# A change to a kernel

A Trainium2 kernel in raw Bass. Each change is traced through the code before it is run; then its result is given, and at the end why.

## The inputs

From the reference program:

~~~python
D_MODEL = 1024
BATCH = 1
SEQ = 256
DEPTH = 1
CHUNK = 64
Q_BLOCK = 128
SSM_WIDTH = D_MODEL // 2
SSM_GROUP = 16
SSM_GROUPS = SSM_WIDTH // SSM_GROUP
SSM_STATE = 64
ATT_HEADS = 4
ATT_SUB_DIM = 64
ATT_V_DIM = 2 * ATT_SUB_DIM
ATT_QK_WIDTH = ATT_HEADS * 2 * ATT_SUB_DIM
ATT_V_WIDTH = ATT_HEADS * ATT_V_DIM
IN_WIDTH = SSM_WIDTH + 2 * ATT_QK_WIDTH + ATT_V_WIDTH + 2 * D_MODEL
N_EXPERTS = 32
TOP_K = 4
D_EXPERT = D_MODEL
SWIGLU_ALPHA = 1.702
SWIGLU_LIMIT = 7.0
MOE_BLOCK = 256
RMS_EPS = 1e-6
kernel_name = "hybrid_s5_diffattn_moe_block"
~~~

The reference program's inputs, by name, type and shape:

~~~text
x: float32 [1, 256, 1024]
norm1_g: float32 [1, 1024]
w_in: float32 [1, 1024, 4096]
b_gate: float32 [1, 2048]
ssm_a_re: float32 [1, 32, 64]
ssm_a_im: float32 [1, 32, 64]
ssm_log_dt: float32 [1, 32]
ssm_b_re: float32 [1, 32, 64, 16]
ssm_b_im: float32 [1, 32, 64, 16]
ssm_c_re: float32 [1, 32, 16, 64]
ssm_c_im: float32 [1, 32, 16, 64]
ssm_d: float32 [1, 512]
ssm_w_glu: float32 [1, 512, 512]
ssm_b_glu: float32 [1, 512]
q_norm_g: float32 [1, 64]
k_norm_g: float32 [1, 64]
lambda_q1: float32 [1, 64]
lambda_k1: float32 [1, 64]
lambda_q2: float32 [1, 64]
lambda_k2: float32 [1, 64]
subln_g: float32 [1, 128]
w_proj_ssm: float32 [1, 512, 1024]
w_proj_att: float32 [1, 512, 1024]
w_out: float32 [1, 1024, 1024]
norm2_g: float32 [1, 1024]
w_router: float32 [1, 1024, 32]
b_router: float32 [1, 32]
w_up: float32 [1, 32, 1024, 2048]
b_up: float32 [1, 32, 2048]
w_down: float32 [1, 32, 1024, 1024]
b_down: float32 [1, 32, 1024]
~~~

## The kernel

This version passes the check below. Parts that the changes do not touch are left out, as marked.

~~~python
import math
from contextlib import ExitStack
import concourse.bass as bass
from concourse import mybir
ALU = mybir.AluOpType
ACT = mybir.ActivationFunctionType
F32 = mybir.dt.float32
I32 = mybir.dt.int32
U32 = mybir.dt.uint32
AX = mybir.AxisListType.X
P = 128
D = 1024
TOK = 256
TT = TOK // P
KT = D // P
G, PS, H = 32, 64, 16
GG = G // 2
S = G * H
L = P // H
NC = TOK // L
# ... lines 21 to 23 left out
CHUNK = 64
E, TOPK = 32, 4
SLOTS = 64
EXTRA = TOK * TOPK // (SLOTS + 1)
# ... lines 28 to 37 left out
LC = 3 * E
RING = 3
SEMS = """diag scale_ps ident a_in c_in b_in vec_in d_in lam_in dve_step pool_step x_sq x_var x_rs xn xT_ps xT dt aT_in
 aT_ps cT_ps trig sincos win_t cp_ready u_sb dram_out u_back q_sq v_sb qk_var qk_rs qk_tm wT_ps wT_sb
 kk_ps kk_sb kk_d m_zero m_in cp_zero U_ps U_sb st_ps st_sb sT_ps s_prev y_ps y_sb yT_ps gelu_sq
 gelu_w gelu_s yT glu_ps glu_s yg gate_sb qkT_ps qkT kz_fill score smax prob lam_e lam_n wt w_ps
# ... lines 44 to 50 stand in the diff
        KB = 256
        arena = ctx.enter_context(nc.sbuf_tensor("arena", [P, 207 * KB], F32))
        u_dram = nc.dram_tensor("u_scratch", (TOK, S), F32, kind="Internal").ap()
        table_dram = nc.dram_tensor("table_scratch", (P, 3), I32, kind="Internal").ap()
        def at(kb, *dims):
            n = 1
            for d in dims:
                n *= d
            o = int(kb * KB)
            v = arena[:, o:o + n]
            names = "abcd"[:len(dims)]
            if len(dims) > 1:
                v = v.rearrange(f"p ({' '.join(names)}) -> p {' '.join(names)}",
                                **{k: d for k, d in zip(names, dims)})
            return v
        UT, DT = KT // 2, KT // 4
        SHARED = UT - 2
        ORDER = (SHARED, *range(SHARED), SHARED + 1)
        ORDER_0 = tuple(range(UT))
        up_w = [[at(16 * j, 2, 2, D) for j in range(UT)] for _ in range(2)]
        up_w[1][SHARED:] = [at(kb, 2, 2, D) for kb in (104, 160)]
# ... lines 72 to 86 left out
        wg = at(68, 4, 4, P)
        u_tm = at(92, TT, S)
        S_sb = at(92, 4, 2, P)
        hx = at(96, TT, D)
# ... lines 91 to 93 left out
        oT = at(104, HEADS, TOK)
        o2 = at(108, HEADS, TOK)
        xnT = at(112, KT, TOK)
        xT = at(84, KT, TOK)
        diag = at(194, TT, P)
        x_scale = at(195, TOK)
        stream = [at(120 + 8 * i, 8, PIECE) for i in range(RING)]
        last_piece = at(112, 8, PIECE)
        gates = at(144, 16, TOK)
# ... lines 103 to 106 left out
        yg = at(160, 4, TOK)
        ge1, ge2 = at(160, L, 4, NC), at(164, L, 4, NC)
        o_rs = at(164, HEADS, TOK)
# ... lines 110 to 116 stand in the diff
        wTs = at(194, 2, 2, P)
        cTr, cTi = at(188, GG, H), at(189, GG, H)
        Pr, Pi = at(190, GG, 9), at(190.75, GG, 9)
# ... lines 120 to 125 left out
        yT = at(196, 4, TOK)
        ident = at(200, P)
        ones = at(200.5, P)
        ltri = at(201, P)
        iota = at(201.5, 5 * SLOTS)
        tq = at(202.75, TOK)
        tk = at(203.75, TOK)
        e0 = at(204.75, SLOTS)
# ... lines 134 to 145 left out
        g1 = sm(0, KT)
# ... lines 147 to 165 left out
        warm = sm(288, 1)
        hv = sm(454, TT)
        hrs = sm(456, TT)
        g2 = sm(458, KT)
        g2_rows = sm(466, KT)
# ... lines 171 to 175 left out
        hT = at(176, KT, TOK)
        bup = at(156, 2, 512)
        bdn = [at(142, 512), at(144, 512)]
        xg = at(192, KT, SLOTS)
        glu_t = at(136, 4 * P)
        lin_t = at(138, 4 * P)
        act_s = lin_t
        sig_t = at(140, 4 * P)
        actT = at(142, 4, 2, SLOTS)
        y_s = at(144, 4 * P)
# ... lines 186 to 193 stand in the diff
        gw_k = at(148, TT, E, TOPK)
        lg = at(152, TT, E)
        top_v = at(152.25, TT, 8)
# ... lines 197 to 199 left out
        rank = at(153.5, TT, E)
        cnt = at(153.75, E)
        ovf = at(153.875, E)
        ovt = at(154, E)
        cum = at(154.125, E)
# ... lines 205 to 211 stand in the diff
        table_i = at(152.75, 4).bitcast(I32)
        B = [ctx.enter_context(nc.psum_tensor(f"bank{i}", [P, 512], F32)) for i in range(8)]
        s = {n: ctx.enter_context(nc.semaphore(n)) for n in SEMS}
# ... lines 215 to 217 left out
        up_in = [[ctx.enter_context(nc.semaphore(f"up{i}_in")) for i in range(UT)]] * 2
        up_in[1] = up_in[0][:SHARED] + [ctx.enter_context(nc.semaphore(f"up{i}_in_odd")) for i in range(SHARED, UT)]
        dn_in = [[ctx.enter_context(nc.semaphore(f"dn{i}_in_{parity}")) for i in range(DT)]
                 for parity in ("even", "odd")]
        piece_used = ctx.enter_context(nc.semaphore("piece_used"))
        bup_in = [ctx.enter_context(nc.semaphore(f"bup_in_{parity}")) for parity in ("even", "odd")]
# ... lines 224 to 254 left out
        w_up, w_dn, b_up = a["w_up"][0], a["w_down"][0], a["b_up"][0]
# ... lines 256 to 260 left out
        def _(sp):
            def load_up_tile(b, e, parity, j):
                sp.dma_start(up_w[parity][j],
                             w_up[bass.ds(e, 1), 2 * P * j:2 * P * (j + 1), :]
                             .rearrange("o (p r) (h n) -> p (o r) h n", r=2, h=2)).then_inc(up_in[parity][j], 16)
            def load_dn(b, e, parity, j):
                sp.dma_start(dn_w[parity][j],
                             w_dn[bass.ds(e, 1), 4 * P * j:4 * P * (j + 1), :]
                             .rearrange("o (p r) n -> p (o r) n", p=P)).then_inc(dn_in[parity][j], 16)
            for t in range(TT):
                sp.dma_start(hx[:, t, :], a["x"][0, P * t:P * t + P, :]).then_inc(x_in[t], 16)
            sp.dma_start(g1, a["norm1_g"][0].rearrange("(k p) -> p k", p=P),
                         allow_slow_non_contiguous=True).then_inc(s["g1_in"], 16)
            for src, o in ((a["ssm_a_re"], 0), (a["ssm_a_im"], 1)):
                sp.dma_start(natA[0:GG, o, :], src[0].rearrange("(g t) p -> g (t p)", t=2))\
                  .then_inc(s["a_in"], 16)
            sp.dma_start(dts[0:GG], a["ssm_log_dt"][0].rearrange("(g t) -> g t", t=2))\
# ... lines 278 to 280 left out
            for i in (*range(21), PIECES - 1, *range(21, PIECES - 1)):
                if i == 12:
                    sp.wait_ge(s["m_zero"], 1)
                    sp.wait_ge(s["kk_d"], 1)
                    for t in range(L):
                        for q in range(4):
                            sp.dma_start(MM[H * t:H * t + H, 8 * q:8 * q + 8, H * t:P],
                                         KK[32 * q:32 * q + H].rearrange("p i t n -> p (i t) n")[:, :, 0:P - H * t])\
                                .then_inc(s["m_in"], 16)
                if i == PIECES - 1:
                    sp.wait_ge(piece_used, 16)
                elif i >= RING:
                    sp.wait_ge(piece_used, i - RING + 1)
                arrived = last_in if i == PIECES - 1 else slot_in[i % RING]
                for dst, src in piece(i):
                    sp.dma_start(dst, src).then_inc(arrived, 16)
                if i == 0:
                    for n, half in enumerate((a["ssm_c_re"], a["ssm_c_im"])):
                        for dup in range(2):
                            sp.dma_start(c_sb[:, n, :, dup, :],
                                         half[0].rearrange("g h p -> (g h) p").rearrange("(i q) p -> q i p", q=P))\
                              .then_inc(s["c_in"], 16)
                if i == 3:
                    for n, name in enumerate(("lambda_q1", "lambda_k1", "lambda_q2", "lambda_k2")):
                        sp.dma_start(lamrow[:, n, :], a[name][0:1, :].to_broadcast([P, SUB]))\
                          .then_inc(s["lam_in"], 16)
                if i == 4:
                    skip = a["ssm_d"][0:1, :].rearrange("o (i q n) -> o q i n", i=4, q=4)
                    for q in range(4):
                        sp.dma_start(dB[32 * q:32 * q + 32].rearrange("p i t h -> p i (t h)"),
                                     skip[:, q].to_broadcast([32, 4, 2 * H])).then_inc(s["d_in"], 16)
                if i == 5:
                    sp.dma_start(bgate, a["b_gate"][0].rearrange("(n p) -> p n", p=P),
                                 allow_slow_non_contiguous=True).then_inc(s["vec_in"], 16)
                    sp.dma_start(subg, a["subln_g"][0].rearrange("(p o) -> p o", o=1)).then_inc(s["vec_in"], 16)
                if i == 6:
                    for t in range(4):
                        sp.dma_start(bglu[32 * t:32 * t + 32],
                                     a["ssm_b_glu"][0][P * t:P * t + P].rearrange("(q r) -> r q", q=4),
                                     allow_slow_non_contiguous=True).then_inc(s["vec_in"], 16)
                if i == 7:
                    for t in range(2):
                        for dst, name in ((qg, "q_norm_g"), (kg, "k_norm_g")):
                            sp.dma_start(dst[64 * t:64 * t + 64], a[name][0].rearrange("(p o) -> p o", o=1))\
                              .then_inc(s["vec_in"], 16)
                if i == 16:
                    sp.wait_ge(s["y_ps"], 1)
                    sp.wait_ge(s["yT_ps"], 2)
                for k in ups_after.get(i, ()):
                    load_up_tile(0, 0, 0, k)
                for j in downs_after.get(i, ()):
                    load_dn(0, 0, 0, j)
            def load_bias(e, parity):
                v = b_up[bass.ds(e, 1), :].rearrange("o (h n c) -> o n h c", h=2, n=2)
# ... lines 335 to 347 stand in the diff
                sp.wait_ge(s["bup_used"], b)
                load_bias(following, 1 - parity)
            def load_up(b, e, parity, order=ORDER):
                for k in range(SHARED):
                    sp.wait_ge(s["up_used"], UT * b - UT + order.index(k) + 1)
                    load_up_tile(b, e, parity, k)
            def load_ahead(b, e, parity):
                sp.wait_ge(s["up_used"], UT * b - UT)
                for k in range(SHARED, UT):
                    load_up_tile(b, e, parity, k)
            def load_downs(b, e, parity):
                for j in range(DT):
                    sp.wait_ge(s["dn_used"], DT * b - 2 * DT + j + 1)
                    load_dn(b, e, parity, j)
# ... lines 362 to 368 stand in the diff
            load_downs(2, 2, 0)
            sp.wait_ge(s["table_in"], 16)
            fourth_last = sp.value_load(table_row[0:1, 2:3], min_val=E - 4, max_val=E + EXTRA - 3)
            last_b = fourth_last + 3
            with sp.Fori(2, TURN, 2) as b:
                this, after, later = expert_of(b), expert_of(b + 1), expert_of(b + 2)
                after_up = expert_of(b + 1)
                load_next_bias(b, after, 0)
                load_up(b, this, 0)
# ... lines 378 to 380 left out
                load_up(b + 1, after_up, 1)
# ... lines 382 to 384 left out
            load_up(TURN, expert_of(TURN), 0)
            load_ahead(TURN + 1, expert_of(TURN + 1), 1)
            with sp.Fori(TURN + 1, last_b, 2) as b:
                this, after, later = expert_of(b), expert_of(b + 1), expert_of(b + 2)
                after_up = expert_of(b + 1)
                load_next_bias(b, after, 1)
                load_up(b, this, 1)
                load_downs(b, this, 1)
                load_ahead(b + 1, after, 0)
                load_next_bias(b + 1, later, 0)
                load_up(b + 1, after_up, 0)
# ... lines 396 to 398 left out
            load_up(last_b, last, 1)
            load_downs(last_b, last, 1)
            for t in range(TT):
                for n in range(2):
                    sp.wait_ge(s["fin"], 2 * t + n + 1)
                    sp.dma_start(out[0, P * t:P * t + P, 512 * n:512 * n + 512],
                                 hx[:, t, 512 * n:512 * n + 512]).then_inc(s["fin_out"], 16)
            sp.wait_ge(s["fin_out"], 64)
        @block.gpsimd
        def _(pool):
            steps = [0]
            def link(ins):
                steps[0] += 1
                ins.then_inc(s["pool_step"], 1)
                pool.wait_ge(s["pool_step"], steps[0])
            pool.memset(warm, 0.0).then_inc(s["warm"], 1)
            pool.wait_ge(s["warm"], 1)
            pool.memset(ones, 1.0)
            link(pool.memset(ident, 0.0))
            pool.affine_select(out=ident, in_=ident, compare_op=ALU.not_equal, fill=1.0, base=0,
                               pattern=[[-1, P]], channel_multiplier=1).then_inc(s["ident"], 1)
            pool.memset(ltri, 1.0)
# ... lines 421 to 423 left out
            link(pool.affine_select(out=ltri, in_=ltri, compare_op=ALU.is_gt, fill=0.0, base=0,
                                    pattern=[[1, P]], channel_multiplier=-1))
            for half in range(2):
                lo = 64 * half
                for row in range(2):
                    q0, k0 = P * row, P * row + CHUNK
                    pool.affine_select(out=tq[lo:lo + 64, q0:q0 + CHUNK], in_=tq[lo:lo + 64, q0:q0 + CHUNK],
                                       compare_op=ALU.not_equal, fill=1.0, base=-row,
                                       pattern=[[0, CHUNK]], channel_multiplier=1)
                    last = pool.affine_select(out=tk[lo:lo + 64, k0:k0 + CHUNK],
                                              in_=tk[lo:lo + 64, k0:k0 + CHUNK],
                                              compare_op=ALU.not_equal, fill=-BIG, base=-row,
                                              pattern=[[0, CHUNK]], channel_multiplier=1)
                link(last)
# ... lines 438 to 444 stand in the diff
            pool.memset(CR[0:64, :, 1, :], 0.0)
            link(pool.memset(CI[0:64, :, 1, :], 0.0))
            pool.memset(CR[64:P, :, 0, :], 0.0)
# ... lines 448 to 451 left out
            for t in range(TT):
                for half in range(2):
                    o = (slice(None), slice(4 * half, 4 * half + 4), slice(P * t, P * t + P))
                    pool.tensor_tensor(xnT[o], xT[o],
                                       x_scale[:, P * t:P * t + P].unsqueeze(1).to_broadcast([P, 4, P]), ALU.mult)\
# ... lines 457 to 468 left out
            for t, lo in ((0, 64), (1, 0)):
                pool.tensor_copy(qz[lo:lo + 64, t], tq[lo:lo + 64].unsqueeze(1).to_broadcast([64, HEADS, TOK]))
                pool.tensor_copy(kz[lo:lo + 64, t], tk[lo:lo + 64].unsqueeze(1).to_broadcast([64, HEADS, TOK]))\
# ... lines 472 to 480 stand in the diff
            pool.dma_start(g2, a["norm2_g"][0].rearrange("(k p) -> p k", p=P),
                           allow_slow_non_contiguous=True).then_inc(s["wr_in"], 16)
            pool.dma_start(g2_rows.rearrange("p (j r) -> p j r", r=2),
                           a["norm2_g"][0].rearrange("(j p r) -> p j r", p=P, r=2),
                           allow_slow_non_contiguous=True).then_inc(s["wr_in"], 16)
            pool.wait_ge(s["out_ps"], 4)
# ... lines 487 to 491 left out
            pool.memset(iota[:, 4 * SLOTS:], 4.0 * TOK).then_inc(s["loop_z"], 1)
# ... lines 493 to 498 left out
        def _(pe):
# ... lines 500 to 509 left out
            for t in range(TT):
                pe.wait_ge(x_in[t], 16)
                for half in range(2):
                    transposes([(B[2 * t + half][:, P * k:P * k + P],
                                 hx[:, t, P * (4 * half + k):P * (4 * half + k) + P]) for k in range(4)])\
# ... lines 515 to 530 left out
            pe.matmul(B[7][:, 0:TOK], ones, diag.rearrange("p t n -> p (t n)"), start=True, stop=True)\
# ... lines 532 to 539 left out
            for i in range(2, 8):
                if i == 4:
                    pe.wait_ge(s["cT"], 1)
                for t in range(TT):
                    z_piece(i, xnT, 2 * (i // 2) + t, t)
            def gate_tile(n):
# ... lines 546 to 551 left out
                for k in range(KT):
                    last = pe.matmul(B[n % 2][:, 0:TOK], slot_of(i)[:, k, P * (n % 2):P * (n % 2) + P],
                                     xnT[:, k, :], start=(k == 0), stop=(k == KT - 1))
                last.then_inc(s["gate_ps"] if n % 2 == 0 else piece_used, 1)
# ... lines 556 to 572 left out
            for half in range(2):
                pe.wait_ge(s["wT_sb"], 5 + half)
# ... lines 575 to 608 left out
            def chunk_outputs():
                pe.wait_ge(s["m_in"], 16 * L * 4)
                for slot in range(4):
                    def o(q):
                        return B[6 + slot // 2][32 * q:32 * q + 32, 256 * (slot % 2):256 * (slot % 2) + 256]
                    for n, (prev, cc) in enumerate(((Spr, CR), (Spi, CI))):
                        for q in range(4):
                            i = 4 * slot + q
                            pe.matmul(o(q), prev[:, i, :], cc[:, i, :, H:H + P], start=(n == 0), stop=False,
                                      skip_group_check=True, tile_position=(0, 32 * q))
# ... lines 619 to 650 left out
            def values(u):
# ... lines 652 to 655 left out
                for j in range(t + 1):
                    last = pe.matmul(B[4 + h // 2][:, TOK * (h % 2) + P * t:TOK * (h % 2) + P * t + P],
# ... lines 658 to 660 left out
            def glu():
                pe.wait_ge(s["wg"], 1)
                pe.wait_ge(s["yT"], 2)
                for q2 in range(4):
                    for q in range(4):
                        last = pe.matmul(B[q2 // 2][:, TOK * (q2 % 2):TOK * (q2 % 2) + TOK],
                                         wg[:, q, q2, :],
# ... lines 668 to 687 left out
            for m in range(2):
                pe.wait_ge(s["o_sq"], m + 1)
                pe.matmul(B[2 + m][:, :], ones, o2[:, 2 * m:2 * m + 2, :],
# ... lines 691 to 693 left out
            for n in range(KT):
# ... lines 695 to 698 left out
                if n == 4:
                    pe.wait_ge(s["o_read"], 2)
                for q in range(4):
                    if n == 0 and q % 2 == 0:
                        pe.wait_ge(s["yg"], q // 2 + 1)
                    last = pe.matmul(B[n // 2][:, TOK * (n % 2):TOK * (n % 2) + TOK],
# ... lines 705 to 711 left out
            for n in range(KT):
                if n % 4 == 0:
                    piece_arrived(19 + n // 4)
                for q in range(4):
                    last = pe.matmul(B[4 + n // 2][:, TOK * (n % 2):TOK * (n % 2) + TOK],
# ... lines 717 to 722 left out
            pe.wait_ge(s["mixed"], 4)
            def up_bias(b, parity):
                pe.wait_ge(bup_in[parity], 16 * b + (16 if parity else 32))
                for h in range(2):
                    for n in range(2):
                        r = 64 * n + 32 * parity
                        last = pe.matmul(B[n][64 * h:64 * h + 64, :], e0[r:r + 1, :], bup[r:r + 1, h, :],
                                         start=True, stop=False, skip_group_check=True)
                last.then_inc(s["bup_used"], 1)
            def turn_h(t, half):
                pe.wait_ge(s["h"], 2 * t + half + 1)
                if t == 1:
                    pe.wait_ge(s["hT"], half + 1)
                transposes([(B[4 + half][:, P * k:P * k + P],
                             hx[:, t, P * (4 * half + k):P * (4 * half + k) + P]) for k in range(4)])\
                    .then_inc(s["hT_ps"], 1)
            def logits(t, half):
                pe.wait_ge(s["wr_g"], 1)
                pe.wait_ge(s["hT"], 2 * t + half + 1)
                for k in range(4 * half, 4 * half + 4):
                    last = pe.matmul(B[6 + t][:, 0:LC], hT[:, k, P * t:P * t + P], wr[:, k, :],
# ... lines 744 to 749 stand in the diff
                    c = i - 21
                    for k in range(4):
                        last = pe.matmul(B[2 * t + c // 2][:, :], mixT[:, 4 * (c % 2) + k, P * t:P * t + P],
                                         halves(i)[:, k, :], start=(c % 2 == 0 and k == 0),
                                         stop=(c % 2 == 1 and k == 3))
                    if c % 2 == 1:
                        last.then_inc(s["out_ps"], 1)
                    if t == 1 and c == 0:
                        turn_h(0, 0)
                        turn_h(0, 1)
                    elif t == 1 and c == 1:
                        logits(0, 0)
# ... lines 762 to 778 stand in the diff
                                         hx[:, t, 512 * n:512 * n + 512], start=(t == 0), stop=(t == TT - 1),
# ... lines 780 to 786 stand in the diff
                for t in range(TT):
                    for n in range(2):
                        r = slice(64 * n, 64 * n + 64)
                        product = pe.matmul(B[4 + 2 * t + n][:, :], swT[r, t, :], y_s[r, :], start=False,
                                            stop=last, skip_group_check=True)
                        if last:
                            product.then_inc(s["summed"], 1)
            def turn_weights():
                pe.wait_ge(s["gw"], 1)
                transposes([(B[3][0:E, P * t:P * t + P], gw[:, t, :]) for t in range(TT)]).then_inc(s["gT_ps"], 1)
            def weighted_biases():
                pe.wait_ge(s["gT"], 1)
                pe.wait_ge(s["bd_in"], 32)
                for t in range(TT):
                    for n in range(2):
                        last = pe.matmul(B[4 + 2 * t + n][:, :], gwT[:, P * t:P * t + P],
                                         bdn[n], start=True, stop=False,
                                         skip_group_check=True)
# ... lines 805 to 816 stand in the diff
                        for n in range(2):
                            for h in range(2):
                                last = pe.matmul(B[n][64 * h:64 * h + 64, :], xg[:, 2 * j + r, :],
# ... lines 820 to 826 stand in the diff
                    pe.wait_ge(s["ysb"], b)
                    scatter()
                pe.wait_ge(s["dsel"], b + 1)
                transposes([(B[3][:, P * t:P * t + P], selw[:, t, :]) for t in range(TT)])\
                    .then_inc(s["swt_ps"], 1)
                if not last_block:
                    gather(b + 2)
# ... lines 834 to 837 left out
                if not last_block:
                    pe.wait_ge(s["glu_sb"], b + 1)
                    up_bias(b + 1, 1 - parity)
                    turn_rows(b + 2)
                pe.wait_ge(s["aT2"], b + 1)
                for k in range(KT):
                    if k % 4 == 0:
                        pe.wait_ge(dn_in[parity][k // 4], 8 * b + (8 if parity else 16))
                    for n in range(2):
                        last = pe.matmul(B[3][64 * n:64 * n + 64, :], actT[:, k % 4, k // 4, :],
                                         dn_w[parity][k // 4][:, k % 4, 512 * n:512 * n + 512],
# ... lines 849 to 857 stand in the diff
            last_b = fourth_last + 3
            with pe.Fori(1, last_b, 2) as b:
                expert_block(b, 1)
# ... lines 861 to 865 left out
        def _(act):
            act.wait_ge(s["warm"], 1)
            act.activation(warm, warm, ACT.Sqrt)
            for t in range(TT):
                act.wait_ge(x_in[t], 16)
                act.activation(x_junk[:, t, :], hx[:, t, :], ACT.Square, accum_out=xs[:, t:t + 1])\
# ... lines 872 to 880 left out
            act.activation(x_scale, B[7][:, 0:TOK], ACT.Copy).then_inc(s["x_rs"], 1)
# ... lines 882 to 903 left out
            def gate(n):
                if n % 2 == 0:
                    act.wait_ge(s["gate_ps"], n // 2 + 1)
                else:
                    act.wait_ge(piece_used, 9 + n // 2)
                act.activation(gates[:, n, :], B[n % 2][:, 0:TOK],
# ... lines 910 to 947 left out
            def softmax(u):
# ... lines 949 to 952 left out
                for sub in range(2):
                    act.activation(probs(u, sub), B[2 + u % 2][:, TOK * sub:TOK * sub + P * (t + 1)], ACT.Exp,
# ... lines 955 to 963 left out
            def turned_w_glu():
                act.wait_ge(s["y_ps"], 2)
                act.wait_ge(slot_in[16 % RING], 16 * sum(len(piece(j)) for j in range(16 % RING, 17, RING)))
                for q in range(4):
                    last = act.activation(wg[:, q].rearrange("p c (t r) -> p c t r", t=4),
                                          pv(16)[:, q, :].rearrange("p (t c r) -> p c t r", t=4, c=4), ACT.Copy)
                last.then_inc(s["wg"], 1)
# ... lines 971 to 981 left out
            def glu_sigmoid():
                for q in range(4):
# ... lines 984 to 987 left out
                    act.activation(yg[:, q, :], B[q // 2][:, TOK * (q % 2):TOK * (q % 2) + TOK],
# ... lines 989 to 1007 left out
            squares(1)
            glu_sigmoid()
            act.wait_ge(s["o_var"], 1)
# ... lines 1011 to 1017 stand in the diff
                act.activation(hT[:, 4 * half:4 * half + 4, P * t:P * t + P],
                               B[4 + half][:, :].rearrange("p (k n) -> p k n", k=4),
                               ACT.Copy).then_inc(s["hT"], 1)
            def h_scale(t):
                act.wait_ge(s["h_var"], t + 1)
                act.activation(hrs[:, t:t + 1], hv[:, t:t + 1], ACT.Sqrt).then_inc(s["h_rs"], 1)
# ... lines 1024 to 1031 left out
            h_turned(1, 1)
            h_scale(1)
            act.wait_ge(s["top_e"], 1)
            for t in range(TT):
# ... lines 1036 to 1042 stand in the diff
                act.wait_ge(s["glu_sb"], b + 1)
                act.activation(sig_t, glu_t, ACT.Sigmoid, scale=ALPHA).then_inc(s["sig"], 1)
                act.wait_ge(s["swt_ps"], b + 1)
                act.activation(swT.rearrange("p a b -> p (a b)"), B[3][:, 0:2 * P], ACT.Copy)\
                    .then_inc(s["swT"], 1)
                if not last_block:
                    gathered_rows(b + 2)
                act.wait_ge(s["aT2_ps"], b + 1)
                act.activation(actT.rearrange("p a b c -> p (a b c)"), B[3][:, :], ACT.Copy)\
                    .then_inc(s["aT2"], 1)
# ... lines 1053 to 1059 stand in the diff
            last_b = fourth_last + 3
            with act.Fori(1, last_b) as b:
                expert_block(b)
            expert_block(last_b, last_block=True)
        @block.vector
        def _(dve):
            steps = [0]
            def link(ins):
                steps[0] += 1
                ins.then_inc(s["dve_step"], 1)
                dve.wait_ge(s["dve_step"], steps[0])
            TTo, TS, STT = dve.tensor_tensor, dve.tensor_scalar, dve.scalar_tensor_tensor
            def turned(t, half):
                dve.wait_ge(s["xT_ps"], 2 * t + half + 1)
                TTo(xT[:, 4 * half:4 * half + 4, P * t:P * t + P],
                    B[2 * t + half][:, :].rearrange("p (k n) -> p k n", k=4),
                    g1[:, 4 * half:4 * half + 4].unsqueeze(2).to_broadcast([P, 4, P]), ALU.mult)\
                    .then_inc(s["xT"], 1)
            dve.wait_ge(s["g1_in"], 16)
            for t in range(TT):
                for half in range(2):
                    turned(t, half)
                x_rms = xs[:, t:t + 1]
                dve.wait_ge(s["x_sq"], t + 1)
                link(TS(x_rms, x_rms, 1.0 / D, EPS, ALU.mult, ALU.add))
                dve.reciprocal(x_rms, x_rms).then_inc(s["x_var"], 1)
            dve.wait_ge(s["x_rs"], 2)
            for t in range(TT):
                last = TS(diag[:, t, :], ident, xr[:, t:t + 1], None, ALU.mult)
            last.then_inc(s["diag"], 1)
            dve.wait_ge(s["dt"], 1)
            dtb = dts[0:GG].unsqueeze(2).to_broadcast([GG, 2, PS])
# ... lines 1092 to 1099 left out
            link(TS(kk, pa[:, 3, :], 1 / (2 * math.pi), ROUND, ALU.mult, ALU.add))
            link(TS(kk, kk, ROUND, None, ALU.subtract))
            link(STT(r, kk, -TWO_PI_1, pa[:, 3, :], ALU.mult, ALU.add))
            link(STT(r, kk, -TWO_PI_2, r, ALU.mult, ALU.add))
            link(STT(r, kk, -TWO_PI_3, r, ALU.mult, ALU.add))
            link(TS(r, r, 3.1415925, -3.1415925, ALU.min, ALU.max))
            link(TS(rc, r, -1.0, None, ALU.mult))
            link(TTo(rc, rc, r, ALU.max))
            TS(rc, rc, -1.0, math.pi / 2, ALU.mult, ALU.add).then_inc(s["trig"], 1)
# ... lines 1109 to 1113 left out
            last.then_inc(s["cT"], 1)
            dve.wait_ge(s["cT"], 1)
            def cmul(outr, outi, ar, ai, br, bi, shape, room=scratch):
# ... lines 1117 to 1127 left out
                TTo(outr, t[0], t[1], ALU.subtract)
                link(TTo(outi, t[2], t[3], ALU.add))
            def per_pair(v, n):
                return v.unsqueeze(2).to_broadcast([P, GG, n])
# ... lines 1132 to 1147 left out
            link(TS(t2, Pr[:, :, 1], 1.0, None, ALU.subtract))
# ... lines 1149 to 1263 left out
            link(TTo(Spr[:, :, 1:], i0[:, :, w], i2[:, :, w], ALU.subtract))
# ... lines 1265 to 1267 left out
            def row_max(u):
# ... lines 1269 to 1272 left out
                link(dve.tensor_reduce(smx[:, u % 2, :], B[2 + u % 2][:, :].rearrange("p (s k) -> p s k", s=2)
                                       [:, :, 0:P * (t + 1)], AX, ALU.max))
                TS(nmx[:, u % 2, :], smx[:, u % 2, :], -SUB ** -0.5, None, ALU.mult).then_inc(s["smax"], 1)
            def difference(u):
# ... lines 1277 to 1283 left out
                link(TS(wu, probs(u, 1), rinv[:, u % 2, 1:2], None, ALU.mult))
                STT(wu, probs(u, 0), rinv[:, u % 2, 0:1], wu, ALU.mult, ALU.add).then_inc(s["wt"], 1)
# ... lines 1286 to 1290 left out
            for m in range(2):
# ... lines 1292 to 1294 left out
                link(TS(ge1[:, o], ge1[:, o], 0.044715, 1.0, ALU.mult, ALU.add))
# ... lines 1296 to 1308 left out
            for m in range(2):
                dve.wait_ge(s["o_ms"], m + 1)
                TS(o_rs[:, 2 * m:2 * m + 2, :].rearrange("p a b -> p (a b)"), B[2 + m][:, :],
                   1.0 / P, EPS, ALU.mult, ALU.add).then_inc(s["o_read"], 1)
            dve.wait_ge(s["o_read"], 2)
            dve.reciprocal(o_rs, o_rs).then_inc(s["o_var"], 1)
            link(TS(lamv[:, 5:6], subg, 1.0 - LAMBDA_INIT, None, ALU.mult))
            dve.wait_ge(s["o_rs"], 1)
            for m in range(2):
                last = STT(oT[:, 2 * m:2 * m + 2, :].rearrange("p a b -> p (a b)"), B[4 + m][:, :],
# ... lines 1319 to 1322 left out
            mf = mixT.rearrange("p n t -> p (n t)")
# ... lines 1324 to 1330 left out
            for f in range(4):
# ... lines 1332 to 1337 left out
                TTo(mf[:, 512 * f:512 * f + 512], mf[:, 512 * f:512 * f + 512], m, ALU.add)\
                    .then_inc(s["mixed"], 1)
            dve.wait_ge(s["wr_in"], 64)
            TTo(wr[:, :, 0:E], wr[:, :, 0:E], g2.unsqueeze(2).to_broadcast([P, KT, E]), ALU.mult)\
                .then_inc(s["wr_g"], 1)
            def h_add(t, n):
                dve.wait_ge(s["out_ps"], 2 * t + n + 1)
                TTo(hx[:, t, 512 * n:512 * n + 512], hx[:, t, 512 * n:512 * n + 512],
                    B[2 * t + n][:, :], ALU.add).then_inc(s["h"], 1)
            def h_variance(t):
                v = hv[:, t:t + 1]
                dve.wait_ge(s["h_sq"], 2 * t + 2)
                link(TTo(v, xs2[:, t, 0:1], xs2[:, t, 1:2], ALU.add))
                link(TS(v, v, 1.0 / D, EPS, ALU.mult, ALU.add))
                dve.reciprocal(v, v).then_inc(s["h_var"], 1)
            def best_of(t):
                dve.wait_ge(s["lg_ps"], t + 1)
                dve.wait_ge(s["h_rs"], t + 1)
                link(STT(lg[:, t, :], B[6 + t][:, 0:E], hrs[:, t:t + 1], brb, ALU.mult, ALU.add))
# ... lines 1357 to 1383 stand in the diff
                    last = TS(dst[:, t, :].rearrange("p (d n) -> p d n", d=copies),
                              iota[:, bass.ds(first, SLOTS)].unsqueeze(1).to_broadcast([P, copies, SLOTS]),
                              rank[:, t, bass.ds(e, 1)],
                              gw[:, t, bass.ds(e, 1)] if weighted else hrs[:, t:t + 1],
                              ALU.is_equal, ALU.mult)
                return last
            def gathered(nth):
                dve.wait_ge(s["xg_ps"], nth)
                TTo(xg.rearrange("p (n j) c -> p j n c", n=2),
                    B[2][:, :].rearrange("p (j n c) -> p j n c", j=4, n=2),
# ... lines 1394 to 1400 stand in the diff
                    one_hot(selg, *after, False).then_inc(s["sel"], 1)
                dve.wait_ge(s["up_used"], UT * b + UT)
                for n in range(2):
                    v = B[n][:, :].rearrange("p (j r two) -> p two r j", r=4, two=2)
                    glu_n, lin_n = [w.rearrange("p (r n j) -> p n r j", r=4, n=2)[:, n] for w in (glu_t, lin_t)]
                    TS(glu_n, v[:, 0], LIMIT, None, ALU.min)
                    last = TS(lin_n, v[:, 1], LIMIT, -LIMIT, ALU.min, ALU.max)
                last.then_inc(s["glu_sb"], 1)
                dve.wait_ge(s["glu_sb"], b + 1)
                STT(lin_t, lin_t, 1.0, glu_t, ALU.add, ALU.mult).then_inc(s["gated"], 1)
                dve.wait_ge(s["gated"], b + 1)
                dve.wait_ge(s["sig"], b + 1)
# ... lines 1413 to 1419 stand in the diff
                last = TS(top_w[:, t, 0:TOPK], top_w[:, t, 0:TOPK], xr[:, t:t + 1], None, ALU.mult)
            link(last)
            for t in range(TT):
                last = TTo(gw_k[:, t], one_k[:, t], top_w[:, t, 0:TOPK].unsqueeze(1).to_broadcast([P, E, TOPK]),
                           ALU.mult)
            link(last)
# ... lines 1426 to 1432 stand in the diff
            link(dve.tensor_tensor_scan(cum, ones[:, 0:E], ovf, 0.0, ALU.mult, ALU.add))
            link(TS(before, cum, iop, None, ALU.is_le))
            dve.tensor_reduce(tabf[:, 0:1], before, AX, ALU.add)
            link(TTo(ovt, before, ovf, ALU.mult))
            link(dve.tensor_reduce(tabf[:, 1:2], ovt, AX, ALU.add))
            link(TS(tabf[:, 3:4], iop, 0.0, None, ALU.is_lt))
            link(TS(tabf[:, 4:5], iop, float(E), tabf[:, 3:4], ALU.add, ALU.mult))
            link(TTo(tabf[:, 0:1], tabf[:, 0:1], tabf[:, 4:5], ALU.add))
            link(TS(tabf[:, 5:6], tabf[:, 0:1], float(E), 4.0 * SLOTS, ALU.is_ge, ALU.mult))
            link(TS(tabf[:, 0:1], tabf[:, 0:1], float(E - 1), None, ALU.min))
            link(TTo(tabf[:, 1:2], iop, tabf[:, 1:2], ALU.subtract))
            link(TS(tabf[:, 1:2], tabf[:, 1:2], 1.0, float(SLOTS), ALU.add, ALU.mult))
            link(TS(tabf[:, 3:4], tabf[:, 3:4], -1.0, 1.0, ALU.mult, ALU.add))
            link(TTo(tabf[:, 1:2], tabf[:, 1:2], tabf[:, 3:4], ALU.mult))
            link(TS(tabf[:, 1:2], tabf[:, 1:2], 0.0, 3.0 * SLOTS, ALU.max, ALU.min))
            link(TTo(tabf[:, 1:2], tabf[:, 1:2], tabf[:, 5:6], ALU.max))
            link(TS(tabf[:, 2:3], cum[:, E - 1:E], 0.5, 0.5 * E + 0.25, ALU.mult, ALU.add))
            link(TS(tabf[:, 2:3], tabf[:, 2:3], ROUND, None, ALU.add))
            link(TS(tabf[:, 2:3], tabf[:, 2:3], ROUND, 2.0, ALU.subtract, ALU.mult))
            link(TS(tabf[:, 2:3], tabf[:, 2:3], 4.0, None, ALU.subtract))
# ... lines 1453 to 1455 left out
            dve.tensor_copy(gwT[0:E], B[3][0:E, 0:TOK]).then_inc(s["gT"], 1)
# ... lines 1457 to 1460 left out
            def entry(b):
                return [dve.value_load(table_row[0:1, bass.ds(3 * b + n, 1)], min_val=0, max_val=m)
                        for n, m in ((0, E - 1), (1, 4 * SLOTS))]
# ... lines 1464 to 1466 left out
            for t in range(TT):
                for n in range(2):
                    dve.wait_ge(s["summed"], 2 * t + n + 1)
                    TTo(hx[:, t, 512 * n:512 * n + 512], hx[:, t, 512 * n:512 * n + 512],
                        B[4 + 2 * t + n][:, :], ALU.add).then_inc(s["fin"], 1)
_INS = ["x", "norm1_g", "w_in", "b_gate", "ssm_a_re", "ssm_a_im", "ssm_log_dt", "ssm_b_re", "ssm_b_im",
        "ssm_c_re", "ssm_c_im", "ssm_d", "ssm_w_glu", "ssm_b_glu", "q_norm_g", "k_norm_g", "lambda_q1",
        "lambda_k1", "lambda_q2", "lambda_k2", "subln_g", "w_proj_ssm", "w_proj_att", "w_out", "norm2_g",
        "w_router", "b_router", "w_up", "b_up", "w_down", "b_down"]
def kernel(**inputs):
# ... lines 1477 to 1485 left out
    out = nc.dram_tensor("out_y", (1, TOK, D), F32, kind="ExternalOutput").ap()
# ... lines 1487 to 1489 left out
~~~

## The check

Each version is built for the chip and then run in the instruction-level simulator with its race detector on. The run must end, and the outputs must be finite and agree with the reference within bounds. A version can fail by a data race, a semaphore race, a deadlock, NaN or inf, wrong values, a read of memory that it has not written, or a refusal by the build. The simulator fills memory that was never written with NaN and refuses most reads of bytes that still belong to an earlier tile.

## Change 1, to the kernel above

~~~diff
--- before.py
+++ after.py
@@ -44,7 +44,7 @@
  w_sb oT_ps o_sq o_ms o_var o_rs oT ps_ssm ps_att mixed h h_sq h_var h_rs wr_g hT_ps hT lg_ps top_e
  top_x gw rk_ps gT_ps gT bd_in bias_ps table_in table sel xr_ps xrow xg_ps xg swt_ps swT glu_sb
  sig act aT2_ps aT2 ysb summed up_used dn_used bup_used dsel fin fin_out wr_in loop_z u_turn
- wg gated cT g1_in gate_ps out_ps rank routed o_read warm""".split()
+ wg gated cT g1_in gate_ps out_ps rank routed o_read row_used warm""".split()
 def mixer_and_experts(nc, a, out):
     ctx = ExitStack()
     with ctx:
@@ -110,7 +110,7 @@
         v_tm = at(168, TT, AW)
         qz = at(172, 2, HEADS, TOK)
         kz = at(180, 2, HEADS, TOK)
-        mixT = at(168, KT, TOK)
+        mixT = at(144, KT, TOK)
         mtmp = at(176, 2, 2 * TOK)
         prob = at(188, 2, 2 * TOK)
         wmix = at(192, 2, TOK)
@@ -186,8 +186,7 @@
         selw = at(146, TT, P)
         swT = at(147, TT, P)
         selg = at(149, TT, SLOTS)
-        R1 = at(192, LC)
-        R2 = at(192.5, LC)
+        R1 = at(192, TT * E)
         wr = at(193, KT, LC)
         brb = at(196, E)
         one_k = at(196.25, TT, E, TOPK)
@@ -205,7 +204,8 @@
         before = at(154.25, E)
         tabf = at(154.375, 16)
         gwT = at(155, TOK)
-        h_junk = [[at(146, 512), at(148, 512)], [at(150, 512), at(198, 512)]]
+        h_junk = at(198, 512)
+        iota_e = at(197.5, E)
         xrow = at(198, 4 * P)
         table_row = at(150, 3 * P).bitcast(I32)
         top_i = at(152.625, TT * 8).bitcast(U32).rearrange("p (t n) -> p t n", t=TT)
@@ -335,13 +335,14 @@
                 for n in range(2):
                     r = 64 * n + 32 * parity
                     sp.dma_start(bup[r:r + 1], v[:, n]).then_inc(bup_in[parity], 16)
+            sp.wait_ge(s["mixed"], 4)
+            load_up_tile(1, 1, 1, SHARED + 1)
             sp.wait_ge(s["out_ps"], 3)
             load_bias(0, 0)
             load_bias(1, 1)
             load_dn(1, 1, 1, 1)
             sp.wait_ge(s["out_ps"], 4)
             load_up_tile(1, 1, 1, SHARED)
-            load_up_tile(1, 1, 1, SHARED + 1)
             sp.wait_ge(s["lg_ps"], 2)
             load_dn(1, 1, 1, 0)
             def load_next_bias(b, following, parity):
@@ -362,7 +363,16 @@
             def expert_of(b):
                 return sp.value_load(table_row[0:1, bass.ds(3 * b, 1)], min_val=0, max_val=E - 1)
             load_next_bias(1, 2, 1)
-            load_up(1, 1, 1, ORDER_0)
+            for r in range(2):
+                if r == 0:
+                    sp.wait_ge(s["row_used"], 1)
+                else:
+                    sp.wait_ge(s["up_used"], 1)
+                sp.dma_start(up_w[1][0][:, r], w_up[1, 0:2 * P, :].rearrange("(p r) (h n) -> r p h n", r=2, h=2)[r])\
+                    .then_inc(up_in[1][0], 16)
+            for k in range(1, SHARED):
+                sp.wait_ge(s["up_used"], k + 1)
+                load_up_tile(1, 1, 1, k)
             for j in range(SHARED, UT):
                 sp.wait_ge(s["up_used"], j + 1)
                 load_up_tile(2, 2, 0, j)
@@ -438,7 +448,7 @@
             for n in range(4):
                 last = pool.memset(e0[32 * n:32 * n + 1, :], 1.0)
             link(last)
-            pool.iota(iota, pattern=[[1, 5 * SLOTS]], base=0, channel_multiplier=0,
+            pool.iota(iota, pattern=[[1, 5 * SLOTS]], base=1, channel_multiplier=0,
                       allow_small_or_imprecise_dtypes=True)
             link(pool.iota(iop, pattern=[[0, 1]], base=-E, channel_multiplier=1,
                            allow_small_or_imprecise_dtypes=True))
@@ -472,9 +482,8 @@
                     .then_inc(s["kz_fill"], 1)
                 pool.wait_ge(s["kz_fill"], t + 1)
             pool.wait_ge(s["yg"], 2)
+            pool.iota(iota_e, pattern=[[1, E]], base=0, channel_multiplier=0, allow_small_or_imprecise_dtypes=True)
             link(pool.memset(wr, 0.0))
-            pool.memset(R1, 0.0)
-            link(pool.memset(R2, 0.0))
             pool.dma_start(wr[:, :, 0:E], a["w_router"][0].rearrange("(k p) n -> p k n", p=P))\
                 .then_inc(s["wr_in"], 16)
             pool.dma_start(brb, a["b_router"][0:1, :].to_broadcast([P, E])).then_inc(s["wr_in"], 16)
@@ -744,6 +753,20 @@
                                      start=(k == 0), stop=(k == KT - 1))
                 if half == 1:
                     last.then_inc(s["lg_ps"], 1)
+            def ranks(t):
+                o = B[6]
+                pe.wait_ge(s["routed"], t + 1)
+                if t == 0:
+                    pe.matmul(o[:, E:LC].rearrange("p (d e) -> p d e", d=2), ones,
+                              R1[:, 0:E].unsqueeze(1).to_broadcast([P, 2, E]), start=True, stop=False,
+                              skip_group_check=True)
+                    pe.matmul(o[:, 0:E], ltri, R1[:, 0:E], start=True, stop=True, skip_group_check=True)\
+                        .then_inc(s["rk_ps"], 1)
+                else:
+                    pe.matmul(o[:, E:2 * E], ltri, R1[:, E:], start=False, stop=True, skip_group_check=True)\
+                        .then_inc(s["rk_ps"], 1)
+                    pe.matmul(o[:, 2 * E:LC], ones, R1[:, E:], start=False, stop=True, skip_group_check=True)\
+                        .then_inc(s["rk_ps"], 1)
             for t in range(TT):
                 for i in range(21, PIECES):
                     piece_arrived(i)
@@ -762,17 +785,25 @@
                         logits(0, 1)
                     elif t == 1 and c == 2:
                         turn_h(1, 0)
+                        ranks(0)
             logits(1, 0)
-            pe.wait_ge(s["h"], 2)
+            turn_h(1, 1)
             up_bias(0, 0)
-            turn_h(1, 1)
             logits(1, 1)
-            pe.wait_ge(s["routed"], 1)
-            o = B[6][:, 0:LC]
-            pe.matmul(o, ltri, R1, start=True, stop=False)
-            pe.matmul(o, ones, R2, start=False, stop=True).then_inc(s["rk_ps"], 1)
+            def gather_first(t):
+                pe.wait_ge(s["sel"], t + 1)
+                for k in range(KT):
+                    n, j, r = k // 4, k // 2 % 2, k % 2
+                    o = B[2][:, :].rearrange("p (j n c) -> p j n c", j=4, n=2)[:, k % 4, n]
+                    last = pe.matmul(o, hx[:, t, 512 * n + 256 * j:512 * n + 256 * j + 256]
+                                     .rearrange("q (p r) -> q r p", r=2)[:, r], selg[:, t, :],
+                                     start=(t == 0), stop=(t == TT - 1), skip_group_check=True)
+                if t == TT - 1:
+                    last.then_inc(s["xg_ps"], 1)
+            gather_first(0)
+            ranks(1)
             def gather(nth):
-                pe.wait_ge(s["sel"], nth)
+                pe.wait_ge(s["sel"], nth + 1)
                 for t in range(TT):
                     for n in range(2):
                         last = pe.matmul(B[2][64 * n:64 * n + 64, :], selg[:, t, :],
@@ -780,7 +811,7 @@
                                          skip_group_check=True)
                 last.then_inc(s["xr_ps"], 1)
             def turn_rows(nth):
-                pe.wait_ge(s["xrow"], nth)
+                pe.wait_ge(s["xrow"], nth - 1)
                 transposes([(B[2][:, P * j:P * j + P], xrow[:, P * j:P * j + P]) for j in range(4)])\
                     .then_inc(s["xg_ps"], 1)
             def scatter(last=False):
@@ -805,12 +836,10 @@
                 last.then_inc(s["bias_ps"], 1)
             def expert_block(b, parity, first=False, last_block=False):
                 pe.wait_ge(s["xg"], b + 1)
-                if first:
-                    turn_weights()
                 order = ORDER_0 if first else ORDER
                 for j in order:
                     if j < SHARED:
-                        pe.wait_ge(up_in[parity][j], 16 * b + 16)
+                        pe.wait_ge(up_in[parity][j], 16 * b + (32 if j == 0 and not first else 16))
                     else:
                         pe.wait_ge(up_in[parity][j], 8 * b + (8 if parity else 16))
                     for r in range(2):
@@ -820,7 +849,11 @@
                                                  up_w[parity][j][:, r, h, 512 * n:512 * n + 512],
                                                  start=False, stop=(j == order[-1] and r == 1),
                                                  skip_group_check=True)
+                        if first and j == 0 and r == 0:
+                            last.then_inc(s["row_used"], 1)
                     last.then_inc(s["up_used"], 1)
+                    if first and j == 1:
+                        turn_weights()
                 if first:
                     weighted_biases()
                 else:
@@ -849,9 +882,7 @@
                                          start=(k == 0), stop=(k == KT - 1), skip_group_check=True)
                     if k % 4 == 3:
                         last.then_inc(s["dn_used"], 1)
-            pe.wait_ge(s["rank"], 1)
-            gather(1)
-            turn_rows(1)
+            gather_first(1)
             expert_block(0, 0, first=True)
             pe.wait_ge(s["table_in"], 16)
             fourth_last = pe.value_load(table_row[0:1, 2:3], min_val=E - 4, max_val=E + EXTRA - 3)
@@ -1011,7 +1042,9 @@
             act.activation(o_rs, o_rs, ACT.Sqrt).then_inc(s["o_rs"], 1)
             def h_square(t, half):
                 act.wait_ge(s["h"], 2 * t + half + 1)
-                act.activation(h_junk[t][half], hx[:, t, 512 * half:512 * half + 512],
+                if t + half > 0:
+                    act.wait_ge(s["h_sq"], 2 * t + half)
+                act.activation(h_junk, hx[:, t, 512 * half:512 * half + 512],
                                ACT.Square, accum_out=xs2[:, t, half:half + 1]).then_inc(s["h_sq"], 1)
             def h_turned(t, half):
                 act.wait_ge(s["hT_ps"], 2 * t + half + 1)
@@ -1036,7 +1069,7 @@
                 act.activation(top_w[:, t, 0:TOPK], top_v[:, t, 0:TOPK], ACT.Exp,
                                bias=xs[:, t:t + 1], accum_out=xr[:, t:t + 1]).then_inc(s["top_x"], 1)
             def gathered_rows(nth):
-                act.wait_ge(s["xr_ps"], nth)
+                act.wait_ge(s["xr_ps"], nth - 1)
                 act.activation(xrow.rearrange("q (j r p) -> q j r p", j=2, r=2),
                                B[2][:, :].rearrange("q (j p r) -> q j r p", j=2, r=2), ACT.Copy).then_inc(s["xrow"], 1)
             def expert_block(b, last_block=False):
@@ -1053,7 +1086,6 @@
                 act.wait_ge(s["dn_used"], DT * b + DT)
                 act.activation(y_s, B[3][:, :], ACT.Copy).then_inc(s["ysb"], 1)
             act.wait_ge(s["loop_z"], 1)
-            gathered_rows(1)
             expert_block(0)
             act.wait_ge(s["table_in"], 16)
             fourth_last = act.value_load(table_row[0:1, 2:3], min_val=E - 4, max_val=E + EXTRA - 3)
@@ -1357,27 +1389,27 @@
                 link(dve.max(top_v[:, t, :], lg[:, t, :]))
                 link(dve.max_index(top_i[:, t, :], top_v[:, t, :], lg[:, t, :]))
                 link(dve.tensor_copy(top_f[:, t, :], top_i[:, t, :]))
-                link(TTo(one_k[:, t], iota[:, 0:E].unsqueeze(2).to_broadcast([P, E, TOPK]),
+                link(TTo(one_k[:, t], iota_e.unsqueeze(2).to_broadcast([P, E, TOPK]),
                          top_f[:, t, 0:TOPK].unsqueeze(1).to_broadcast([P, E, TOPK]), ALU.is_equal))
-                link(dve.tensor_reduce(R1[:, E * t:E * t + E], one_k[:, t], AX, ALU.add))
+                dve.tensor_reduce(R1[:, E * t:E * t + E], one_k[:, t], AX, ALU.add).then_inc(s["routed"], 1)
             h_add(0, 0)
             h_add(0, 1)
             h_variance(0)
             h_add(1, 0)
+            def ranked(t):
+                dve.wait_ge(s["rk_ps"], t + 1)
+                STT(rank[:, t], B[6][:, E * t:E * t + E], 1.0, R1[:, E * t:E * t + E], ALU.add, ALU.mult)\
+                    .then_inc(s["rank"], 1)
+                dve.wait_ge(s["rank"], t + 1)
+                TS(selg[:, t, :], iota[:, 0:SLOTS], rank[:, t, 0:1], hrs[:, t:t + 1], ALU.is_equal, ALU.mult)\
+                    .then_inc(s["sel"], 1)
             best_of(0)
-            link(dve.tensor_copy(R2[:, E:2 * E], R1[:, 0:E]))
+            ranked(0)
             h_add(1, 1)
             h_variance(1)
             best_of(1)
-            TTo(R2[:, 2 * E:], R1[:, 0:E], R1[:, E:2 * E], ALU.add).then_inc(s["routed"], 1)
+            ranked(1)
             TS(xs, top_v[:, :, 0], -1.0, None, ALU.mult).then_inc(s["top_e"], 1)
-            dve.wait_ge(s["rk_ps"], 1)
-            o = B[6][:, 0:LC]
-            link(STT(rank.rearrange("p t e -> p (t e)"), o[:, 0:TT * E], 1.0, R1[:, 0:TT * E],
-                     ALU.add, ALU.mult))
-            link(dve.tensor_copy(cnt, o[:, 2 * E:]))
-            TS(rank, rank, 1.0, None, ALU.subtract).then_inc(s["rank"], 1)
-            dve.wait_ge(s["rank"], 1)
             def one_hot(dst, e, first, weighted):
                 copies = 2 if weighted else 1
                 for t in range(TT):
@@ -1394,7 +1426,10 @@
                     g2_rows.rearrange("p (n j) -> p j n", n=2).unsqueeze(3).to_broadcast([P, 4, 2, SLOTS]),
                     ALU.mult).then_inc(s["xg"], 1)
             def expert_block(b, this, after):
-                dve.wait_ge(s["xr_ps"], b + 1)
+                if this is None:
+                    dve.wait_ge(s["xg_ps"], 1)
+                else:
+                    dve.wait_ge(s["xr_ps"], b)
                 if this is not None:
                     one_hot(selw, *this, True).then_inc(s["dsel"], 1)
                 if after is not None:
@@ -1413,7 +1448,9 @@
                 TTo(act_s, lin_t, sig_t, ALU.mult).then_inc(s["act"], 1)
                 if after is not None:
                     gathered(b + 2)
-            one_hot(selg, 0, 0, False).then_inc(s["sel"], 1)
+            gathered(1)
+            dve.wait_ge(s["rk_ps"], 3)
+            link(dve.tensor_copy(cnt, B[6][:, 2 * E:LC]))
             dve.wait_ge(s["top_x"], 2)
             link(dve.reciprocal(xr, xr))
             for t in range(TT):
@@ -1426,7 +1463,6 @@
             dve.tensor_reduce(gw, gw_k, AX, ALU.add).then_inc(s["gw"], 1)
             dve.wait_ge(s["gw"], 1)
             one_hot(selw, 0, 0, True).then_inc(s["dsel"], 1)
-            gathered(1)
             link(TS(ovf, cnt, float(SLOTS), None, ALU.is_gt))
             link(STT(ovf, cnt, 2.0 * SLOTS, ovf, ALU.is_gt, ALU.add))
             link(STT(ovf, cnt, 3.0 * SLOTS, ovf, ALU.is_gt, ALU.add))
~~~

### Trace

1. Hunks in order.
 - SEMS gains `row_used`.
 - `mixT` moves from 168 to 144 KiB.
 - `R1` shrinks to 64 columns and `R2` goes.
 - `h_junk` becomes one buffer at 198; `iota_e` is new at 197.5.
 - SP loads odd tile 3 after `mixed` 4, and splits tile 0 of block 1 into two row loads.
 - `iota` starts at 1; Pool writes `iota_e` and drops two memsets.
 - PE gains `ranks(t)` (B[6]) and `gather_first(t)` (B[2]), and moves `up_bias(0, 0)` and `turn_weights`.
 - Counts of `sel`, `xrow`, `xr_ps` and `up_in[.][0]` shift.
 - ACT chains `h_sq` and drops `gathered_rows(1)`.
 - DVE gains `ranked(t)`, moves `gathered(1)` and reads `cnt` late.

2. Does `mixT` at 144 to 152 collide? It lies on `gates` n = 0..7, and the mixing lines that read them are partly left out. Later, `selg` at 149 to 149.5 is written by `ranked` while PE may still read `mixT` in t = 1, c = 3. Each `mixT` n takes 1 KiB, so 149 to 149.5 is n = 5, tokens 0..127. The c = 3 matmuls read tokens 128..255, at 149.5 to 150. The t = 0 readers precede `ranks(0)` on PE, whose `rk_ps` 1 is awaited by `dve.wait_ge(s["rk_ps"], t + 1)`. Closed. `lg`, `top_v`, `top_i` and `rank` start at 152 or above.

3. Is odd tile 3 (160 to 176) free at `mixed` 4? It covers `yg`, `o_rs`, `v_tm` and part of `qz`. The projections that need them must finish before DVE can mix, and `mixT` is no longer there. Closed.

4. Split load of tile 0. Block 0 waits 16. Block 1 receives 16 + 16 more, total 48, and the wait is 16·1 + 32 = 48. Block 2 needs 64, and its wait is 16·2 + 32 = 64. Row r = 0 loads after `row_used` 1, set by the last r = 0 matmul of j = 0; row 1 loads after `up_used` 1. The source `"(p r) (h n) -> r p h n"`[r] is [128, 2, 1024] and matches `up_w[1][0][:, r]`. No early meeting of the wait is possible, since 48 is the whole sum.

5. Counts. `sel` is 1 and 2 from `ranked`, 3 from block 0; `gather(2)` waits nth + 1 = 3. `gather(2)` raises `xr_ps` to 1, and `gathered_rows(2)` waits 1, then `turn_rows(2)` waits `xrow` 1. `xg_ps` is 1 from `gather_first(1)`, 2 from `turn_rows(2)`. DVE block 1 waits `xr_ps` 1 before it rewrites `selg`; block 0 waits `xg_ps` 1. All agree. `turn_weights` after j = 1 waits `gw`, which DVE reaches through `rk_ps` 3 and `top_x`, both independent of block 0. No cycle appears.

6. `up_bias(0, 0)` writes B[0] and B[1], and its `h` ≥ 2 wait is gone. `turn_h(1, 1)` now stands before it and waits `h` 4. Closed.

7. `iota_e` is written by Pool before `link(pool.memset(wr, 0.0))`, and DVE reaches it after `wr_in` 64. Each Q7 core is FIFO, so the memset's completion on all cores covers it. The missing zeroing of `R1` is harmless: `R1[:, E * t:E * t + E]` is written before `routed` t + 1. `xg` (192 to 194) later covers `R1`, but `xg_ps` 1 comes after both `ranks` on PE.

8. New rank base: `rank` is (exclusive count + 1) times selection, so 0 when unselected, and `iota` 1..64 matches. Both sides shift by one.

9. Does the accumulation in `ranks` hold? t = 0 first issues `o[:, E:LC]` with `start=True, stop=False`, setting the bits of columns 32..95. It then issues `pe.matmul(o[:, 0:E], ltri, R1[:, 0:E], start=True, ...)` in the same bank on all four quadrants. The Trainium skill's PSUM page states that such a first matmul clears the bits over the whole 2 KiB bank of the quadrants written, not only its own columns. So columns 32..95 keep data but lose their bits. No matmul to B[6] in between sets them again: `logits(1, .)` writes B[7].
 At t = 1, `o[:, E:2 * E]` and `o[:, 2 * E:LC]` run with `start=False` on clear bits and overwrite. The tile 0 counts vanish: token tile 1 ranks restart from 1, and `cnt` counts tile 1 alone. Slots of one expert are then shared by a token of each tile.

10. `gather_first` repeats it. For t = 0, k = 0..7 each write 64 columns of B[2] with `start=(t == 0)`. Each start clears the bits of the seven other pieces. After k = 7 only that piece's columns have bits. At t = 1, k = 0..6 overwrite with tile 1's contribution and only k = 7 adds. First-block rows chosen from tile 0 therefore lose tile 0's data in seven of eight pieces. The old `gather` interleaved two groups in B[2] on different quadrants, which stay independent.
 All columns are written, so values stay finite; `skip_group_check=True` removes the group check's complaint.

11. Is the early `rk_ps` 2 ordered? `ranks(1)` increments on its first matmul, then writes columns 64..95 of B[6] by a second. DVE, released by 2, reads B[6] columns 32..63 in `ranked(1)`. The bytes are disjoint, but nothing orders the read against the second matmul, and the PSUM page counts same bank and quadrant as a collision whatever the columns. The overlap depends on timing: the matmul has already been queued right behind. This is a possible conflict; the `cnt` read waits 3 and is safe.

12. `h_junk` reuse is chained by `act.wait_ge(s["h_sq"], 2 * t + half)`, and `xrow` at the same place is written on ACT only after `h_scale(1)` has waited for `h_var` 2, which DVE raises after its wait for `h_sq` 4. Closed.

13. Weighing. Steps 9 and 10 corrupt numbers on every schedule: expert 0's rows lose tile 0 data and slots collide, with no error raised and no hang. Step 11 may be met earlier in time, but it depends on the DVE read landing while a short matmul is in flight. The forecast is finite wrong outputs, with a B[6] bank conflict as the second candidate.

Verdict before the run: it gives wrong values (chance of passing: 14 in 100).

### Result

The version failed with a data race.

~~~text
PsumBankConflict: PSUM bank conflict (core 0): DVE READ(bank6) and the earlier PE WRITE(bank6) both use PSUM bank 6, partitions 0-31, and nothing orders them: the earlier instruction is PE instruction #623 and engine DVE is only synchronized with PE instructions through #622.
Prior Instruction I-1606 :  PE Matmult out=[dt.float32@bank6_set+64:[[512, 128], [1, 32]]] in=[dt.float32@arena_set+49184:[[52992, 128], [1, 32]], dt.float32@arena_set+51328:[[52992, 128], [1, 128]]] start_tensor_calc=False stop_tensor_calc=True tile_size=(128, 128) tile_position=(0, 0)  update:S[rk_ps]++1
Current Instruction I-2824 : DVE TensorScalarPtr wait:S[rk_ps]>=2 out=[dt.float32@arena_set+39328:[[52992, 128], [1, 32]]] in=[dt.float32@bank6_set+32:[[512, 128], [1, 32]], 1, dt.float32@arena_set+49184:[[52992, 128], [1, 32]]] op0=AluOpType.add reverse0=False op1=AluOpType.mult reverse1=False apply_transpose=False is_tensor_scalar_addr=False is_scalar_tensor_tensor=True is_tensor_tensor_scan=False negate_second_output=False  update:S[rank]++1
~~~

## Trying a fix

Step 11 found it: `rk_ps` 2 comes from PE #622; I-1606 (#623) still writes bank 6 from column 64 while DVE I-2824 reads columns 32..63. Only the last matmul of `ranks(1)` may increment. The start-flag faults of steps 9 and 10 hold too and are mended.

~~~diff
--- before.py
+++ after.py
@@ -758,12 +758,10 @@
                 pe.wait_ge(s["routed"], t + 1)
                 if t == 0:
+                    pe.matmul(o[:, 0:E], ltri, R1[:, 0:E], start=True, stop=True, skip_group_check=True)
                     pe.matmul(o[:, E:LC].rearrange("p (d e) -> p d e", d=2), ones,
                               R1[:, 0:E].unsqueeze(1).to_broadcast([P, 2, E]), start=True, stop=False,
-                              skip_group_check=True)
-                    pe.matmul(o[:, 0:E], ltri, R1[:, 0:E], start=True, stop=True, skip_group_check=True)\
-                        .then_inc(s["rk_ps"], 1)
+                              skip_group_check=True).then_inc(s["rk_ps"], 1)
                 else:
-                    pe.matmul(o[:, E:2 * E], ltri, R1[:, E:], start=False, stop=True, skip_group_check=True)\
-                        .then_inc(s["rk_ps"], 1)
+                    pe.matmul(o[:, E:2 * E], ltri, R1[:, E:], start=False, stop=True, skip_group_check=True)
                     pe.matmul(o[:, 2 * E:LC], ones, R1[:, E:], start=False, stop=True, skip_group_check=True)\
                         .then_inc(s["rk_ps"], 1)
@@ -798,5 +796,5 @@
                     last = pe.matmul(o, hx[:, t, 512 * n + 256 * j:512 * n + 256 * j + 256]
                                      .rearrange("q (p r) -> q r p", r=2)[:, r], selg[:, t, :],
-                                     start=(t == 0), stop=(t == TT - 1), skip_group_check=True)
+                                     start=(t == 0 and k == 0), stop=(t == TT - 1), skip_group_check=True)
                 if t == TT - 1:
                     last.then_inc(s["xg_ps"], 1)
@@ -1450,5 +1448,5 @@
                     gathered(b + 2)
             gathered(1)
-            dve.wait_ge(s["rk_ps"], 3)
+            dve.wait_ge(s["rk_ps"], 2)
             link(dve.tensor_copy(cnt, B[6][:, 2 * E:LC]))
             dve.wait_ge(s["top_x"], 2)
~~~

`rk_ps` now reaches 1 and 2 only after each tile's last bank 6 matmul, and the `cnt` wait matches at 2. Columns 32..95 are started last, so their bits survive until tile 1 adds. In bank 2 only k = 0 clears, and the other pieces overwrite on clear bits. The remaining risk is a later fault in the moved buffers or loads, whose left-out users the first message may have hidden. Chance of passing: 77 in 100.

The patched version passed the check.

The patched version passed, so the counts of `rk_ps` and the bank 6 order hold in the simulator; it was not run on a chip. The patch cures the fault and gives up one overlap: `ranked(1)` now also waits for the count matmul into `o[:, 2 * E:LC]`. The swap in `ranks(0)` and the `k == 0` start were not run alone, so that run does not prove either of them needed.

## Why change 1 failed

The deciding rule goes by bank and quadrant, whatever the columns, and comes from the Trainium skill's PSUM page and from the message. Before the change `rk_ps` was raised once, on the second and last rank matmul into bank 6.

A chip is exposed as well: that page reports a collision error and mostly wrong read data when a TensorE write and a VectorE read overlap in one bank and quadrant. Whether these two overlap in time on a chip is not run.

The trace in hindsight. Step 11 named the exact pair; step 13 ranked it wrongly. It said the conflict "depends on the DVE read landing while a short matmul is in flight". That was assumed: the message says "nothing orders them", a matter of semaphores and not of timing. The printed `rk_ps` wait of 2 against increments 2 and 3 shows the missing order on every schedule, and it is met before outputs are compared.

Steps 9 and 10 follow the PSUM page's zero-region rule and look sound, but the first run stopped before their effect could show, so the wrong values are not run. The patched version has neither fault. In `ranks(0)` the start into columns 32 to 95 now comes last, so their bits stay set for tile 1, while columns 0 to 31 are already complete and keep their data. In `gather_first`, `start=(t == 0 and k == 0)` clears the bits of bank 2 once; the later pieces overwrite, and tile 1 then adds.

To carry over. When a group of matmuls into one PSUM bank is split so that its semaphore rises part-way, check whether a later matmul can still write that bank and quadrant while the released engine reads or writes it, whatever the columns. Such a pair on two engines, if nothing orders it, is reported by the race detector without regard to timing.
